# Weight splitting for a third of the later projections moved onto GpSimd DMA queues with an accumulating transfer

A Trainium2 kernel in Tile, reviewed for correctness before it was run.

## The reference

~~~python
import jax, jax.numpy as jnp
from jax import lax
import numpy as np
D_MODEL = 2048
BATCH = 1
SEQ = 256
DEPTH = 2
CHUNK = 64
N_MIXERS = 2
N_HGRN_LAYERS = (DEPTH + 1) // 2
N_GMLP_LAYERS = DEPTH // 2
HGRN_EXPAND = 128
HGRN_HEADS = D_MODEL // HGRN_EXPAND
FORGET_DIM = HGRN_HEADS * HGRN_EXPAND
HGRN_HEAD_V = D_MODEL // HGRN_HEADS
HGRN_IN_WIDTH = 2 * FORGET_DIM + 2 * D_MODEL
GMLP_BLOCK = 128
GMLP_HALF = D_MODEL
GMLP_GROUPS = 16
GMLP_GROUP_DIM = GMLP_HALF // GMLP_GROUPS
D_FF = 4 * D_MODEL
NORM_EPS = 1e-6
kernel_name = "hgrn2_gmlp_interleaved_trunk"
def rms_norm(x, gain):
    xf = x.astype(jnp.float32)
    y = xf * lax.rsqrt(jnp.mean(xf * xf, axis=-1, keepdims=True) + NORM_EPS)
    return (y * gain.astype(jnp.float32)).astype(x.dtype)
def layer_norm(x, gain, bias):
    xf = x.astype(jnp.float32)
    mu = jnp.mean(xf, axis=-1, keepdims=True)
    xc = xf - mu
    y = xc * lax.rsqrt(jnp.mean(xc * xc, axis=-1, keepdims=True) + NORM_EPS)
    return (y * gain.astype(jnp.float32) + bias.astype(jnp.float32)).astype(x.dtype)
def hgrn2_mixer(h, w_in, w_out, g_norm, lb):
    B, S, _ = h.shape
    proj = h @ w_in
    q, f, i, g = jnp.split(proj, [FORGET_DIM, 2 * FORGET_DIM, 2 * FORGET_DIM + D_MODEL], axis=-1)
    q = jax.nn.silu(q.astype(jnp.float32))
    forget = lb + (1.0 - lb) * jax.nn.sigmoid(f.astype(jnp.float32))
    k = 1.0 - forget
    log_f = jnp.log(forget)
    v = i.astype(jnp.float32)
    nc = S // CHUNK
    def to_chunks(t, d):
        return t.reshape(B, nc, CHUNK, HGRN_HEADS, d).transpose(1, 0, 3, 2, 4)
    qc = to_chunks(q, HGRN_EXPAND)
    kc = to_chunks(k, HGRN_EXPAND)
    gc = to_chunks(log_f, HGRN_EXPAND)
    vc = to_chunks(v, HGRN_HEAD_V)
    causal = jnp.tril(jnp.ones((CHUNK, CHUNK), dtype=bool))
    def step(state, inp):
        q_t, k_t, g_t, v_t = inp
        b = jnp.cumsum(g_t, axis=2)
        o_inter = jnp.einsum('bhtd,bhde->bhte', q_t * jnp.exp(b), state)
        rel = b[:, :, :, None, :] - b[:, :, None, :, :]
        decay = jnp.exp(jnp.where(causal[:, :, None], rel, -jnp.inf))
        scores = jnp.einsum('bhtd,bhtsd,bhsd->bhts', q_t, decay, k_t)
        o = o_inter + jnp.einsum('bhts,bhse->bhte', scores, v_t)
        b_last = b[:, :, -1:, :]
        new_state = (jnp.exp(b_last[:, :, 0, :])[..., None] * state
                     + jnp.einsum('bhsd,bhse->bhde', k_t * jnp.exp(b_last - b), v_t))
        return new_state, o
    state0 = jnp.zeros((B, HGRN_HEADS, HGRN_EXPAND, HGRN_HEAD_V), jnp.float32)
    _, o = lax.scan(step, state0, (qc, kc, gc, vc))
    o = o.transpose(1, 0, 3, 2, 4).reshape(B, S, HGRN_HEADS, HGRN_HEAD_V)
    o = o * lax.rsqrt(jnp.mean(o * o, axis=-1, keepdims=True) + NORM_EPS) * g_norm.astype(jnp.float32)
    gate = jax.nn.silu(g.astype(jnp.float32)).reshape(B, S, HGRN_HEADS, HGRN_HEAD_V)
    o = (o * gate).reshape(B, S, D_MODEL).astype(h.dtype)
    return o @ w_out
def gmlp_mixer(h, w_in, w_out, ln_gain, ln_bias, w_spatial, b_spatial):
    B, S, _ = h.shape
    z = jax.nn.gelu(h @ w_in, approximate=False)
    u, v = jnp.split(z, 2, axis=-1)
    v = layer_norm(v, ln_gain, ln_bias)
    nb = S // GMLP_BLOCK
    v = v.reshape(B, nb, GMLP_BLOCK, GMLP_GROUPS, GMLP_GROUP_DIM)
    chunk_id = jnp.arange(GMLP_BLOCK) // CHUNK
    mask = chunk_id[None, :] <= chunk_id[:, None]
    w = jnp.where(mask[None], w_spatial, 0)
    mixed = jnp.einsum('gts,bnsgc->bntgc', w, v) + b_spatial.T[None, None, :, :, None]
    out = u * mixed.reshape(B, S, GMLP_HALF)
    return out @ w_out
def sq_relu_mlp(h, w1, w2):
    a = jax.nn.relu(h @ w1)
    return (a * a) @ w2
def setup_inputs(seed: int = 0) -> dict:
    key = jax.random.key(seed)
    ks = jax.random.split(key, 16)
    f32 = jnp.float32
    nrm = lambda k, shape, scale: jax.random.normal(k, shape, f32) * scale
    return {
        "x": nrm(ks[0], (BATCH, SEQ, D_MODEL), 1.0),
        "norm_mix": 1.0 + nrm(ks[1], (DEPTH, D_MODEL), 0.05),
        "norm_mlp": 1.0 + nrm(ks[2], (DEPTH, D_MODEL), 0.05),
        "final_norm": 1.0 + nrm(ks[3], (D_MODEL,), 0.05),
        "hgrn_w_in": nrm(ks[4], (N_HGRN_LAYERS, D_MODEL, HGRN_IN_WIDTH), D_MODEL ** -0.5),
        "hgrn_w_out": nrm(ks[5], (N_HGRN_LAYERS, D_MODEL, D_MODEL), D_MODEL ** -0.5),
        "hgrn_g_norm": 1.0 + nrm(ks[6], (N_HGRN_LAYERS, HGRN_HEAD_V), 0.05),
        "hgrn_lb_logits": nrm(ks[7], (DEPTH + 1, FORGET_DIM), 0.5),
        "gmlp_w_in": nrm(ks[8], (N_GMLP_LAYERS, D_MODEL, 2 * GMLP_HALF), D_MODEL ** -0.5),
        "gmlp_w_out": nrm(ks[9], (N_GMLP_LAYERS, GMLP_HALF, D_MODEL), GMLP_HALF ** -0.5),
        "gmlp_ln_gain": 1.0 + nrm(ks[10], (N_GMLP_LAYERS, GMLP_HALF), 0.05),
        "gmlp_ln_bias": nrm(ks[11], (N_GMLP_LAYERS, GMLP_HALF), 0.02),
        "gmlp_w_spatial": nrm(ks[12], (N_GMLP_LAYERS, GMLP_GROUPS, GMLP_BLOCK, GMLP_BLOCK), GMLP_BLOCK ** -0.5),
        "gmlp_b_spatial": 1.0 + nrm(ks[13], (N_GMLP_LAYERS, GMLP_GROUPS, GMLP_BLOCK), 0.1),
        "mlp_w1": nrm(ks[14], (DEPTH, D_MODEL, D_FF), D_MODEL ** -0.5),
        "mlp_w2": nrm(ks[15], (DEPTH, D_FF, D_MODEL), D_FF ** -0.5),
    }
def reference(x, norm_mix, norm_mlp, final_norm, hgrn_w_in, hgrn_w_out, hgrn_g_norm,
              hgrn_lb_logits, gmlp_w_in, gmlp_w_out, gmlp_ln_gain, gmlp_ln_bias,
              gmlp_w_spatial, gmlp_b_spatial, mlp_w1, mlp_w2):
    lb_table = jnp.cumsum(jax.nn.softmax(hgrn_lb_logits.astype(jnp.float32), axis=0), axis=0)
    h = x
    for i in range(DEPTH):
        j = i // N_MIXERS
        hn = rms_norm(h, norm_mix[i])
        if i % N_MIXERS == 0:
            mix = hgrn2_mixer(hn, hgrn_w_in[j], hgrn_w_out[j], hgrn_g_norm[j], lb_table[i])
        else:
            mix = gmlp_mixer(hn, gmlp_w_in[j], gmlp_w_out[j], gmlp_ln_gain[j], gmlp_ln_bias[j],
                             gmlp_w_spatial[j], gmlp_b_spatial[j])
        h = h + mix.astype(h.dtype)
        h = h + sq_relu_mlp(rms_norm(h, norm_mlp[i]), mlp_w1[i], mlp_w2[i]).astype(h.dtype)
    return rms_norm(h, final_norm)
_drawn_inputs = setup_inputs
def setup_inputs(seed=0):
    import zlib
    import numpy as np
    out = dict(_drawn_inputs(seed))
    spreads = {}
    factors = {'gmlp_ln_gain': 3.694, 'gmlp_ln_bias': 8.0}
    for name, (base, spread) in spreads.items():
        noise = np.random.default_rng([zlib.crc32(name.encode()), seed]).standard_normal(out[name].shape)
        drawn = base * np.exp(spread * noise) if base else spread * noise
        out[name] = __import__('jax').numpy.asarray(drawn.astype(out[name].dtype))
    for name, factor in factors.items():
        out[name] = (out[name] * factor).astype(out[name].dtype)
    return out
~~~

## The kernel before

This version passed the check below.

~~~python
from contextlib import ExitStack, nullcontext
import concourse.bass as bass
import concourse.tile as tile
from concourse import mybir
from concourse._compat import with_exitstack
from concourse.masks import make_identity
F32 = mybir.dt.float32
FR = mybir.dt.float32r
U8 = mybir.dt.uint8
AF = mybir.ActivationFunctionType
ALU = mybir.AluOpType
PSUM = bass.MemoryType.PSUM
P = 128
T = 256
D = 2048
KT = D // P
NP = KT // 2
FF = 8192
EPS = 1e-6
ECAP = 2.0e9
WARM = 7
PRIO_EV = 100
PRIO = 50
def f32(ap):
    return ap.bitcast(F32)
@with_exitstack
def trunk(ctx: ExitStack, tc: tile.TileContext, x, norm_mix, norm_mlp, final_norm, hgrn_w_in, hgrn_w_out,
          hgrn_g_norm, hgrn_lb_logits, gmlp_w_in, gmlp_w_out, gmlp_ln_gain, gmlp_ln_bias, gmlp_w_spatial,
          gmlp_b_spatial, mlp_w1, mlp_w2, level_masks, out):
    nc = tc.nc
    V, S, G, M = nc.vector, nc.scalar, nc.gpsimd, nc.tensor
    cp = ctx.enter_context(tc.tile_pool(name="cp", bufs=1))
    rawp = ctx.enter_context(tc.tile_pool(name="rawp", bufs=3))
    wtp = ctx.enter_context(tc.tile_pool(name="wtp", bufs=5))
    evp = ctx.enter_context(tc.tile_pool(name="evp", bufs=2))
    psw = ctx.enter_context(tc.tile_pool(name="psw", bufs=2, space=PSUM))
    pss = ctx.enter_context(tc.tile_pool(name="pss", bufs=4, space=PSUM))
    def bank(name):
        return pss.tile([P, 512], F32, tag="ps", name=name)
    ident = cp.tile([P, P], F32, name="ident")
    make_identity(nc, ident)
    ones = cp.tile([P, P], F32, name="ones")
    G.memset(ones, 1.0)
    onesr = cp.tile([P, P], FR, name="onesr")
    V.tensor_copy(onesr, ones)
    epsc = cp.tile([P, 1], F32, name="epsc")
    G.memset(epsc, EPS)
    mhalf = cp.tile([P, 4], F32, name="mhalf")
    G.memset(mhalf, -0.5)
    mone = cp.tile([P, 4], F32, name="mone")
    G.memset(mone, -1.0)
    hT = [cp.tile([P, 2, T], F32, name=f"hT{i}") for i in range(NP)]
    S1 = [cp.tile([P, 2, 512], FR, name=f"s1_{i}") for i in range(NP)]
    S2 = [cp.tile([P, 2, 512], FR, name=f"s2_{i}") for i in range(NP)]
    specs = []
    def add(w, r0, cols, width=256):
        for c in cols:
            specs.append((w, r0, c * width, width))
    for hp in range(NP):
        for s in (1, 0, 2, 3):
            specs.append((hgrn_w_in[0], 0, s * D + hp * 256, 256))
    add(hgrn_w_out[0], 0, range(8))
    for g in range(4):
        add(mlp_w1[0], 0, range(g * 8, g * 8 + 8))
        add(mlp_w2[0], g * D, range(8))
    add(gmlp_w_in[0], 0, range(4, 8), 512)
    add(gmlp_w_in[0], 0, range(8))
    add(gmlp_w_out[0], 0, range(8))
    for g in range(4):
        add(mlp_w1[1], 0, range(g * 8, g * 8 + 8))
        if g < 3:
            add(mlp_w2[1], g * D, range(4), 512)
        else:
            add(mlp_w2[1], g * D, range(3), 512)
            add(mlp_w2[1], g * D, range(6, 8))
    ready = {}
    state = {"load": 0, "use": 0}
    def load_part(n, raw, k0, k1):
        w, r0, c0, width = specs[n]
        kr = 2048 // width
        nc.sync.dma_start(
            out=raw[:, k0 % kr:k0 % kr + k1 - k0, :],
            in_=w[r0 + k0 * P:r0 + k1 * P, c0:c0 + width].rearrange("(k p) n -> p k n", p=P))
    def raw_tile(n, c):
        raw = rawp.tile([P, 2048], F32, tag="raw", name=f"raw{n}_{c}")
        return raw.rearrange("p (k n) -> p k n", n=specs[n][3])
    def split_weights(n, raw, q, parts=1):
        width = specs[n][3]
        kw = 1024 // width
        wt = wtp.tile([P, 2048], FR, tag="wt", name=f"wt{n}_{q}").rearrange("p (k n) -> p k n", k=kw)
        src = raw[:, kw * (q % 2):kw * (q % 2) + kw, :]
        with tc.high_priority(offset=PRIO if n > 1 else 0):
            for i in range(parts):
                kk = slice(i * kw // parts, (i + 1) * kw // parts)
                S.copy(wt[:, kk, 0:width], src[:, kk, :])
                V.tensor_tensor(wt[:, kk, width:2 * width], src[:, kk, :], f32(wt[:, kk, 0:width]), op=ALU.subtract)
        ready.setdefault(n, []).append(wt)
    def prefetch():
        n = state["load"]
        if n >= len(specs):
            return
        state["load"] = n + 1
        kr = 2048 // specs[n][3]
        for c in range(KT // kr):
            raw = raw_tile(n, c)
            load_part(n, raw, kr * c, kr * c + kr)
            for q in range(2):
                split_weights(n, raw, 2 * c + q)
    def take():
        n = state["use"]
        state["use"] = n + 1
        while state["load"] <= n + 1 and state["load"] < len(specs):
            prefetch()
        return ready.pop(n), psw.tile([P, 2, 512], F32, tag="pw", name=f"pw{n}")
    def mm_feat(pt, wts, xs, ks=range(KT)):
        for k in ks:
            wt = wts[k // 4][:, k % 4, :]
            xk = xs[k // 2][:, k % 2, :]
            for n in range(2):
                M.matmul(pt[:, n, :], lhsT=wt[:, n * P:(n + 1) * P], rhs=xk, start=(k == 0), stop=False)
                M.matmul(pt[:, n, 256:512], lhsT=wt[:, 256 + n * P:256 + (n + 1) * P], rhs=xk[:, 0:256],
                         start=False, stop=(k == KT - 1))
    def mm_tok(pt, wts, xs):
        for k in range(KT):
            wt = wts[k // 4][:, k % 4, :]
            xk = xs[k // 2][:, k % 2, :]
            for n in range(2):
                pn = pt[:, n, :]
                M.matmul(pn, lhsT=xk[:, n * P:(n + 1) * P], rhs=wt, start=(k == 0), stop=False)
                M.matmul(pn[:, 256:512], lhsT=xk[:, 256 + n * P:256 + (n + 1) * P], rhs=wt[:, 0:256],
                         start=False, stop=(k == KT - 1))
    def mm_wide(pt, wts, xs):
        for k in range(KT):
            wt = wts[k // 2][:, k % 2, :]
            xk = xs[k // 2][:, k % 2, :]
            for n in range(2):
                hi, lo = xk[:, n * P:(n + 1) * P], xk[:, 256 + n * P:256 + (n + 1) * P]
                M.matmul(pt[:, n, :], lhsT=hi, rhs=wt[:, 0:512], start=(k == 0), stop=False)
                M.matmul(pt[:, n, :], lhsT=hi, rhs=wt[:, 512:1024], start=False, stop=False)
                M.matmul(pt[:, n, :], lhsT=lo, rhs=wt[:, 0:512], start=False, stop=(k == KT - 1))
    def evac(pt, name, dst=None, tag="z", R=None):
        tb = evp.tile([P, 2, T], F32, tag="tb", name=f"tb_{name}")
        if dst is None:
            dst = evp.tile([P, 2, T], F32, tag=tag, name=f"z_{name}")
        with tc.high_priority(offset=PRIO_EV):
            S.copy(tb, pt[:, :, 256:512])
            V.tensor_tensor(dst, pt[:, :, 0:256], tb, op=ALU.add)
        if R is not None:
            V.tensor_tensor(dst, dst, R.unsqueeze(1).to_broadcast([P, 2, T]), op=ALU.mult)
        return dst
    def evac_tok(pt, name, dst, col):
        tb = evp.tile([P, 2, T], F32, tag="tb", name=f"tb_{name}")
        for j in range(2):
            with tc.high_priority(offset=PRIO_EV):
                S.activation(tb[:, j, :], pt[:, j, 256:512], AF.Copy, scale=col[:, j:j + 1])
                V.scalar_tensor_tensor(dst[:, j, :], pt[:, j, 0:256], col[:, j:j + 1], tb[:, j, :],
                                       op0=ALU.mult, op1=ALU.add)
    def split(dst, src):
        S.copy(dst[:, :, 0:256], src)
        V.tensor_tensor(dst[:, :, 256:512], src, f32(dst[:, :, 0:256]), op=ALU.subtract)
    def gained(dst, src, col):
        tg = late2.tile([P, 2, T], F32, tag="a", name="tg")
        for j in range(2):
            G.tensor_scalar(tg[:, j, :], src[:, j, :], col[:, j:j + 1], None, op0=ALU.mult)
        split(dst, tg)
    masks = cp.tile([P, 5, P], U8, name="masks")
    rows0 = cp.tile([32, P], F32, name="rows0")
    rows = cp.tile([81, P], F32, name="rows")
    cols0 = cp.tile([P, 32], F32, name="cols0")
    cols = cp.tile([P, 81], F32, name="cols")
    if WARM:
        wps = bank("wps")
        for i in range(WARM):
            M.matmul(wps[:, 0:P], lhsT=ones, rhs=ones, start=True, stop=True)
    warm = cp.tile([P, 1], F32, name="warm")
    S.activation(warm, epsc, AF.Exp)
    R0 = cp.tile([P, T], F32, name="R0")
    r0c = cp.tile([P, 2], F32, name="r0c")
    with tc.tile_pool(name="x0", bufs=1) as x0, tc.tile_pool(name="x1", bufs=2) as x1:
        xt = [x0.tile([P, 2, 512], F32, name=f"xt{c}") for c in range(4)]
        ssp = x0.tile([P, 2, 4], F32, name="ssp")
        nc.scalar.dma_start(out=rows0, in_=norm_mix.rearrange("l (k p) -> (l k) p", p=P))
        raws = [[raw_tile(0, 0), raw_tile(0, 1)],
                [raw_tile(1, 0), x0.tile([P, 8, 256], F32, name="raw1_1")]]
        for c in range(4):
            for h in range(2 if c == 0 else 1):
                w = 256 if c == 0 else 512
                nc.sync.dma_start(out=xt[c][:, :, h * w:(h + 1) * w],
                                  in_=x[0, :, c * 512 + h * w:c * 512 + (h + 1) * w].rearrange("(a p) d -> p a d", p=P))
                if c == 0:
                    load_part(0, raws[0][0], 2 * h, 2 * h + 2)
            for n in range(2):
                if n or c:
                    load_part(n, raws[n][c // 2], 4 * c, 4 * c + 4)
        pw = [psw.tile([P, 2, 512], F32, tag="pw", name=f"pw{n}") for n in range(2)]
        pc = bank("pc0")
        M.transpose(pc[:, 0:32], rows0, ident[0:32, 0:32])
        V.tensor_copy(cols0, pc[:, 0:32])
        for c in range(4):
            for i in (2 * c, 2 * c + 1):
                pt = bank(f"xT{i}")
                for k in range(2):
                    o = (2 * i + k) % 4
                    for j in range(2):
                        M.transpose(pt[:, k * T + j * P:k * T + (j + 1) * P], xt[c][:, j, o * P:(o + 1) * P], ident)
                for k in range(2):
                    g = cols0[:, 2 * i + k:2 * i + k + 1]
                    ptk = pt[:, k * T:(k + 1) * T]
                    S.activation(S1[i][:, k, 0:256], ptk, AF.Copy, scale=g)
                    V.scalar_tensor_tensor(S1[i][:, k, 256:512], ptk, g, f32(S1[i][:, k, 0:256]),
                                           op0=ALU.mult, op1=ALU.subtract)
                if i % 2:
                    S.copy(hT[i].rearrange("p a t -> p (a t)"), pt)
                else:
                    V.tensor_copy(hT[i].rearrange("p a t -> p (a t)"), pt)
            for n in range(2):
                split_weights(n, raws[n][c // 2], c, parts=1 if c or n else 2)
                mm_feat(pw[n], ready[n], S1, range(4 * c, 4 * c + 4))
        state["load"] = state["use"] = 2
        nc.sync.dma_start(out=rows[0:32, :], in_=norm_mlp.rearrange("l (k p) -> (l k) p", p=P))
        nc.sync.dma_start(out=rows[32:80, :], in_=hgrn_lb_logits.rearrange("l (k p) -> (l k) p", p=P))
        nc.sync.dma_start(out=rows[80:81, :], in_=hgrn_g_norm)
        mf32 = x0.tile([P, 5, P], F32, name="mf32")
        nc.sync.dma_start(out=mf32, in_=level_masks.rearrange("l p t -> p l t"))
        G.tensor_copy(masks, mf32)
        pc = bank("pc")
        M.transpose(pc[:, 0:81], rows, ident[0:81, 0:81])
        V.tensor_copy(cols, pc[:, 0:81])
        for c in range(4):
            for j in range(2):
                junk = x1.tile([P, 512], F32, tag="junk", name=f"junk{c}{j}")
                if j:
                    V.scalar_tensor_tensor(junk, xt[c][:, j, :], 1.0, xt[c][:, j, :], op0=ALU.mult, op1=ALU.mult,
                                           accum_out=ssp[:, j, c:c + 1])
                else:
                    S.activation(junk, xt[c][:, j, :], AF.Square, accum_out=ssp[:, j, c:c + 1])
        s2 = x0.tile([P, 2, 2], F32, name="s2")
        V.tensor_tensor(s2, ssp[:, :, 0:2], ssp[:, :, 2:4], op=ALU.add)
        ms = x0.tile([P, 2], F32, name="ms")
        V.tensor_tensor(ms, s2[:, :, 0], s2[:, :, 1], op=ALU.add)
        V.tensor_scalar(ms, ms, 1.0 / D, EPS, op0=ALU.mult, op1=ALU.add)
        G.tensor_tensor(r0c, ms, mhalf[:, 0:2], op=ALU.pow)
    def spread(R, col, name):
        pq = bank(f"pb_{name}")
        for j in range(2):
            dg = evp.tile([P, P], F32, tag="dg", name=f"dg_{name}{j}")
            V.tensor_scalar(dg, ident, col[:, j:j + 1], None, op0=ALU.mult)
            M.matmul(pq[:, j * P:(j + 1) * P], lhsT=ones, rhs=dg, start=True, stop=True)
        S.copy(R, pq[:, 0:T])
    lbw = cp.tile([P, 6, KT], F32, name="lbw")
    lg = cols[:, 32:80].rearrange("p (l h) -> p l h", l=3)
    V.tensor_tensor(lbw[:, 0, :], lg[:, 0, :], lg[:, 1, :], op=ALU.max)
    V.tensor_tensor(lbw[:, 0, :], lbw[:, 0, :], lg[:, 2, :], op=ALU.max)
    for l in range(3):
        V.tensor_tensor(lbw[:, 1 + l, :], lg[:, l, :], lbw[:, 0, :], op=ALU.subtract)
    S.activation(lbw[:, 1:4, :], lbw[:, 1:4, :], AF.Exp)
    V.tensor_tensor(lbw[:, 4, :], lbw[:, 1, :], lbw[:, 2, :], op=ALU.add)
    V.tensor_tensor(lbw[:, 4, :], lbw[:, 4, :], lbw[:, 3, :], op=ALU.add)
    V.reciprocal(lbw[:, 5, :], lbw[:, 4, :])
    lb = cp.tile([P, KT], F32, name="lb")
    V.tensor_tensor(lb, lbw[:, 1, :], lbw[:, 5, :], op=ALU.mult)
    a4 = cp.tile([P, KT], F32, name="a4")
    V.tensor_scalar(a4, lb, -0.25, 0.25, op0=ALU.mult, op1=ALU.add)
    ma4 = cp.tile([P, KT], F32, name="ma4")
    V.tensor_scalar(ma4, a4, -1.0, None, op0=ALU.mult)
    gn2 = cp.tile([P, 1], F32, name="gn2")
    V.tensor_scalar(gn2, cols[:, 80:81], 0.5, None, op0=ALU.mult)
    with tc.tile_pool(name="hg", bufs=1) as hg, tc.tile_pool(name="hg2", bufs=2) as hg2:
        reset = hg.tile([P, 8, 64], F32, name="reset")
        G.memset(reset, 1.0)
        G.memset(reset[:, :, 0:1], 0.0)
        Pm = [hg.tile([P, 2, 3, P], F32, name=f"Pm{i}") for i in range(2)]
        for t in Pm:
            G.memset(t, 0.0)
        def wide(pool, tag, name):
            return pool.tile([P, 2, T], F32, tag=tag, name=f"{tag}_{name}")
        def flat(t):
            return t.rearrange("p a t -> p (a t)")
        for hp in range(NP):
            h0 = 2 * hp
            if hp:
                wts, pt = take()
                mm_feat(pt, wts, S1)
            else:
                pt = pw[0]
                prefetch()
                spread(R0, r0c, "a")
            zf = evac(pt, f"f{hp}", R=R0)
            e = wide(hg, "e", hp)
            S.activation(e, zf, AF.Exp, scale=-1.0)
            V.tensor_scalar(flat(e), flat(e), ECAP, None, op0=ALU.min)
            thf = wide(hg, "thf", hp)
            S.activation(thf, zf, AF.Tanh, scale=0.5)
            l1 = wide(hg, "l1", hp)
            l2 = wide(hg, "gx", f"l2_{hp}")
            with tc.high_priority(offset=PRIO_EV):
                for j in range(2):
                    S.activation(l1[:, j, :], e[:, j, :], AF.Ln, scale=lb[:, h0 + j:h0 + j + 1], bias=1.0)
                ln = S.activation(l2, e, AF.Ln, bias=1.0)
            if hp:
                pending(ln)
            V.tensor_tensor(l1, l1, l2, op=ALU.subtract)
            c = wide(hg, "c", hp)
            V.tensor_tensor_scan(flat(c), reset.rearrange("p a b -> p (a b)"), flat(l1), 0.0,
                                 op0=ALU.mult, op1=ALU.add)
            k = wide(hg, "k", hp)
            for j in range(2):
                V.tensor_scalar(k[:, j, :], thf[:, j, :], ma4[:, h0 + j:h0 + j + 1], a4[:, h0 + j:h0 + j + 1],
                                op0=ALU.mult, op1=ALU.add)
            if hp:
                wts, pt = take()
                mm_feat(pt, wts, S1)
            else:
                pt = pw[1]
            zq = evac(pt, f"q{hp}", R=R0)
            thq = wide(hg, "thf", f"q{hp}")
            S.activation(thq, zq, AF.Tanh, scale=0.5)
            q = wide(hg, "q", hp)
            V.scalar_tensor_tensor(flat(q), flat(thq), 1.0, flat(zq), op0=ALU.add, op1=ALU.mult)
            Gs = []
            for h in (32, 16, 8):
                dl = wide(hg2, "dl", f"{hp}_{h}")
                cv = flat(c).rearrange("p (b j i) -> p b j i", j=2, i=h)
                dv = flat(dl).rearrange("p (b j i) -> p b j i", j=2, i=h)
                nb = 256 // h
                ref = cv[:, :, 0, h - 1:h].to_broadcast([P, nb, h])
                V.tensor_tensor(dv[:, :, 0, :], ref, cv[:, :, 0, :], op=ALU.subtract)
                V.tensor_tensor(dv[:, :, 1, :], cv[:, :, 1, :], ref, op=ALU.subtract)
                S.activation(dl, dl, AF.Exp)
                gl = wide(hg2, "gl", f"{hp}_{h}")
                gv = flat(gl).rearrange("p (b j i) -> p b j i", j=2, i=h)
                for j, src in ((0, k), (1, q)):
                    sv = flat(src).rearrange("p (b j i) -> p b j i", j=2, i=h)
                    V.tensor_tensor(gv[:, :, j, :], dv[:, :, j, :], sv[:, :, j, :], op=ALU.mult)
                Gs.append((gl, gl))
            dd = wide(hg2, "dl", f"{hp}_d")
            cv = flat(c).rearrange("p (b i) -> p b i", i=8)
            V.tensor_tensor(flat(dd).rearrange("p (b i) -> p b i", i=8), cv,
                            cv[:, :, 3:4].to_broadcast([P, 64, 8]), op=ALU.subtract)
            qd = wide(hg, "qd", hp)
            kd = wide(hg, "kd", hp)
            S.activation(qd, dd, AF.Exp)
            S.activation(kd, dd, AF.Exp, scale=-1.0)
            V.tensor_tensor(qd, qd, q, op=ALU.mult)
            V.tensor_tensor(kd, kd, k, op=ALU.mult)
            Gs.append((kd, qd))
            de = wide(hg2, "dl", f"{hp}_e")
            c8 = flat(c).rearrange("p (b i) -> p b i", i=64)
            V.tensor_tensor(flat(de).rearrange("p (b i) -> p b i", i=64), c8[:, :, 63:64].to_broadcast([P, 8, 64]),
                            c8, op=ALU.subtract)
            ek = wide(hg, "l1", f"ek{hp}")
            S.activation(ek, de, AF.Exp)
            eq = wide(hg, "e", f"eq{hp}")
            S.activation(eq, c, AF.Exp)
            def ch(t):
                return t.rearrange("p a (m i) -> p a m i", i=64)
            g64 = wide(hg, "g64", hp)
            V.tensor_tensor(ch(g64)[:, :, 0::2, :], ch(ek)[:, :, 0::2, :], ch(k)[:, :, 0::2, :], op=ALU.mult)
            V.tensor_tensor(ch(g64)[:, :, 1::2, :], ch(eq)[:, :, 1::2, :], ch(q)[:, :, 1::2, :], op=ALU.mult)
            Gs.append((g64, g64))
            gx = wide(hg, "gx", hp)
            V.tensor_tensor(ch(gx)[:, :, 0::3, :], ch(g64)[:, :, 0::3, :],
                            ch(eq)[:, :, 1:3, 63:64].to_broadcast([P, 2, 2, 64]), op=ALU.mult)
            V.tensor_tensor(ch(gx)[:, :, 1, :], ch(ek)[:, :, 1, :], ch(k)[:, :, 1, :], op=ALU.mult)
            V.tensor_tensor(ch(gx)[:, :, 2, :], ch(eq)[:, :, 2, :], ch(q)[:, :, 2, :], op=ALU.mult)
            pm = Pm[hp % 2]
            for li, (kl, ql) in enumerate(Gs):
                sc = bank(f"sc{hp}_{li}")
                scv = sc.rearrange("p (a b t) -> p a b t", a=2, b=2)
                for j in range(2):
                    for b in range(2):
                        M.matmul(scv[:, j, b, :], lhsT=kl[:, j, b * P:(b + 1) * P], rhs=ql[:, j, b * P:(b + 1) * P],
                                 start=True, stop=True)
                V.copy_predicated(pm[:, :, 0::2, :],
                                  masks[:, li:li + 1, :].unsqueeze(1).to_broadcast([P, 2, 2, P]), scv)
            sx = bank(f"sx{hp}")
            sxv = sx.rearrange("p (a t) -> p a t", a=4)
            for j in range(2):
                M.matmul(sxv[:, j, :], lhsT=gx[:, j, 0:P], rhs=gx[:, j, P:T], start=True, stop=True)
            S.copy(pm[:, :, 1, :], sxv[:, 0:2, :])
            wts, pt = take()
            mm_tok(pt, wts, S1)
            v = wide(hg2, "v", hp)
            evac_tok(pt, f"i{hp}", v, r0c)
            po = bank(f"po{hp}")
            pov = po.rearrange("p (a t) -> p a t", a=2)
            for j in range(2):
                M.matmul(pov[:, j, :], lhsT=v[:, 0, j * P:(j + 1) * P], rhs=pm[:, j, 0:2, :], start=True, stop=False)
                M.matmul(pov[:, j, P:T], lhsT=v[:, 1, j * P:(j + 1) * P], rhs=pm[:, j, 2, :], start=False, stop=True)
            o2 = wide(hg, "e", f"o2_{hp}")
            S.activation(o2, pov, AF.Square)
            pn = bank(f"pn{hp}")
            o2s = hg.tile([P, 2, 512], FR, tag="o2s", name=f"o2s{hp}")
            S.copy(o2s[:, 0, :], flat(o2))
            V.tensor_tensor(o2s[:, 1, :], flat(o2), f32(o2s[:, 0, :]), op=ALU.subtract)
            for j in range(2):
                M.matmul(pn, lhsT=onesr, rhs=o2s[:, j, :], start=(j == 0), stop=(j == 1))
            wts, pt = take()
            mm_feat(pt, wts, S1)
            zg = evac(pt, f"g{hp}", R=R0)
            sg = wide(hg, "sg", hp)
            S.activation(sg, zg, AF.Tanh, scale=0.5)
            V.scalar_tensor_tensor(flat(sg), flat(sg), 1.0, flat(zg), op0=ALU.add, op1=ALU.mult)
            def norm(ln=None, hp=hp, po=po, pn=pn, sg=sg):
                rs = wide(hg, "qd", f"rs{hp}")
                with tc.issue_after(ln.ins) if ln is not None else nullcontext(), tc.high_priority(offset=PRIO_EV):
                    S.activation(flat(rs), pn, AF.Ln, scale=1.0 / P, bias=epsc)
                S.activation(rs, rs, AF.Exp, scale=-0.5)
                on = wide(hg, "kd", f"on{hp}")
                V.scalar_tensor_tensor(flat(on), po, gn2, flat(rs), op0=ALU.mult, op1=ALU.mult)
                V.tensor_tensor(on, on, sg, op=ALU.mult)
                split(S2[hp], on)
            pending = norm
        pending()
    late = ctx.enter_context(tc.tile_pool(name="late", bufs=1))
    late2 = ctx.enter_context(tc.tile_pool(name="late2", bufs=2))
    class Stats:
        def __init__(self, name):
            self.name = name
            self.acc = late.tile([P, 2, T], F32, tag="ssacc", name=f"ss_{name}")
        def put(self, i):
            if i == 0:
                S.activation(self.acc, hT[0], AF.Square)
            else:
                sq = late2.tile([P, 2, T], F32, tag="a", name=f"sq_{self.name}{i}")
                S.activation(sq, hT[i], AF.Square)
                G.tensor_tensor(self.acc, self.acc, sq, op=ALU.add)
        def column(self, power):
            tot = late.tile([P, T], F32, tag="sstot", name=f"tot_{self.name}")
            G.tensor_tensor(tot, self.acc[:, 0, :], self.acc[:, 1, :], op=ALU.add)
            pq = bank(f"pq_{self.name}")
            for j in range(2):
                M.matmul(pq[:, j:j + 1], lhsT=tot[:, j * P:(j + 1) * P], rhs=ones[:, 0:1], start=True, stop=True)
            m = late.tile([P, 2], F32, name=f"m_{self.name}")
            V.tensor_scalar(m, pq[:, 0:2], 1.0 / D, EPS, op0=ALU.mult, op1=ALU.add)
            col = late.tile([P, 2], F32, name=f"col_{self.name}")
            G.tensor_tensor(col, m, power[:, 0:2], op=ALU.pow)
            return col
    def out_proj(stats, gain0):
        for i in range(NP):
            wts, pt = take()
            mm_feat(pt, wts, S2)
            y = evac(pt, f"op{i}")
            V.tensor_tensor(hT[i], hT[i], y, op=ALU.add)
            stats.put(i)
            gained(S1[i], hT[i], cols[:, gain0 + 2 * i:gain0 + 2 * i + 2])
    def ff_in():
        for i in range(NP):
            wts, pt = take()
            mm_feat(pt, wts, S1)
            z = evac(pt, f"ff{i}")
            a = late2.tile([P, 2, T], F32, tag="a", name=f"a{i}")
            V.scalar_tensor_tensor(a.rearrange("p a t -> p (a t)"), z.rearrange("p a t -> p (a t)"), 0.0,
                                   z.rearrange("p a t -> p (a t)"), op0=ALU.max, op1=ALU.mult)
            split(S2[i], a)
    st = Stats("c")
    out_proj(st, 0)
    st_c = st
    R2 = late.tile([P, T], F32, name="R2")
    st = Stats("d")
    ym = tc.tile_pool(name="ym", bufs=1)
    yacc = ym.__enter__().tile([P, NP, 2, T], F32, name="yacc")
    for g in range(4):
        ff_in()
        if g == 0:
            spread(R2, st_c.column(mone), "c")
        for i in range(NP):
            wts, pt = take()
            mm_feat(pt, wts, S2)
            if g == 0:
                evac(pt, f"w2_{g}_{i}", dst=yacc[:, i])
            else:
                y = evac(pt, f"w2_{g}_{i}")
                V.tensor_tensor(yacc[:, i], yacc[:, i], y, op=ALU.add)
            if g == 3:
                y2 = late2.tile([P, 2, T], F32, tag="a", name=f"y2_{i}")
                V.tensor_tensor(y2, yacc[:, i], R2.unsqueeze(1).to_broadcast([P, 2, T]), op=ALU.mult)
                V.tensor_tensor(hT[i], hT[i], y2, op=ALU.add)
                st.put(i)
                gained(S1[i], hT[i], cols0[:, 16 + 2 * i:16 + 2 * i + 2])
    ym.__exit__(None, None, None)
    R1 = late.tile([P, T], F32, name="R1")
    with tc.tile_pool(name="gm", bufs=1) as gm, tc.tile_pool(name="gm2", bufs=2) as gm2:
        vt = gm.tile([P, 2, D], F32, name="vt")
        ws = vt[:, 0, :].rearrange("p (g s) -> p g s", g=KT)
        nc.sync.dma_start(out=ws, in_=gmlp_w_spatial[0].rearrange("g t s -> t g s"))
        bb = gm.tile([P, KT, P], F32, name="bb")
        nc.sync.dma_start(out=bb.rearrange("p g t -> p (g t)"),
                          in_=gmlp_b_spatial.rearrange("o g t -> o (g t)").partition_broadcast(P))
        wsT = gm.tile([P, KT, P], F32, name="wsT")
        for g4 in range(4):
            pb = bank(f"wsT{g4}")
            for g in range(4):
                M.transpose(pb[:, g * P:(g + 1) * P], ws[:, g4 * 4 + g, :], ident)
            S.copy(wsT[:, g4 * 4:g4 * 4 + 4, :].rearrange("p g t -> p (g t)"), pb)
        G.memset(wsT[64:128, :, 0:64], 0.0)
        bst = gm.tile([P, 2, 4, 6], F32, name="bst")
        for i in range(4):
            wts, pt = take()
            mm_wide(pt, wts, S1)
            if i == 0:
                r1c = st.column(mhalf)
            if i == 1:
                spread(R1, r1c, "d")
            for j in range(2):
                vs = vt[:, j, i * 512:(i + 1) * 512]
                with tc.high_priority(offset=PRIO_EV):
                    S.activation(vs, pt[:, j, :], AF.Gelu, scale=r1c[:, j:j + 1])
                V.bn_stats(bst[:, j, i, :], vs)
        mv = gm.tile([P, 2, 2], F32, name="mv")
        for j in range(2):
            V.bn_aggr(mv[:, j, :], bst[:, j].rearrange("p a b -> p (a b)"))
        vr = gm.tile([P, 2], F32, name="vr")
        V.tensor_scalar(vr, mv[:, :, 1], EPS, None, op0=ALU.add)
        lr = gm.tile([P, 2], F32, name="lr")
        G.tensor_tensor(lr, vr, mhalf[:, 0:2], op=ALU.pow)
        for i in range(NP):
            gb = gm2.tile([P, 2, 256], F32, tag="gb", name=f"gb{i}")
            nc.sync.dma_start(out=gb[:, 0, :], in_=gmlp_ln_gain[:, i * 256:(i + 1) * 256].partition_broadcast(P))
            nc.sync.dma_start(out=gb[:, 1, :], in_=gmlp_ln_bias[:, i * 256:(i + 1) * 256].partition_broadcast(P))
            sl = vt[:, :, i * 256:(i + 1) * 256]
            for j in range(2):
                V.tensor_scalar(sl[:, j, :], sl[:, j, :], mv[:, j, 0:1], lr[:, j:j + 1],
                                op0=ALU.subtract, op1=ALU.mult)
            V.tensor_tensor(sl, sl, gb[:, 0:1, :].to_broadcast([P, 2, 256]), op=ALU.mult)
            V.tensor_tensor(sl, sl, gb[:, 1:2, :].to_broadcast([P, 2, 256]), op=ALU.add)
        for i in range(NP):
            wts, pt = take()
            mm_feat(pt, wts, S1)
            z = evac(pt, f"u{i}", R=R1)
            S.activation(z, z, AF.Gelu)
            pm = bank(f"mix{i}")
            pmv = pm.rearrange("p (a b t) -> p a b t", a=2, b=2)
            for j in range(2):
                g = 2 * i + j
                for b in range(2):
                    M.matmul(pmv[:, j, b, :], lhsT=vt[:, b, g * P:(g + 1) * P], rhs=wsT[:, g, :],
                             start=True, stop=True)
            mx = late2.tile([P, 2, T], F32, tag="a", name=f"mx{i}")
            V.tensor_tensor(mx.rearrange("p a (b t) -> p a b t", b=2), pmv,
                            bb[:, 2 * i:2 * i + 2, :].unsqueeze(2).to_broadcast([P, 2, 2, P]), op=ALU.add)
            V.tensor_tensor(z, z, mx, op=ALU.mult)
            split(S2[i], z)
    st = Stats("e")
    out_proj(st, 16)
    fin = ctx.enter_context(tc.tile_pool(name="fin", bufs=1))
    fin2 = ctx.enter_context(tc.tile_pool(name="fin2", bufs=2))
    ht = fin.tile([P, 2, D], F32, name="ht")
    for i in range(NP):
        for k in range(2):
            pb = bank(f"hTT{i}{k}")
            for j in range(2):
                M.transpose(pb[:, j * P:(j + 1) * P], hT[i][:, k, j * P:(j + 1) * P], ident)
            o = (2 * i + k) * P
            S.copy(ht[:, :, o:o + P], pb[:, 0:T].rearrange("p (a d) -> p a d", a=2))
    fnb = fin.tile([P, D], F32, name="fnb")
    nc.sync.dma_start(out=fnb, in_=final_norm.rearrange("(o d) -> o d", o=1).partition_broadcast(P))
    ssf = fin.tile([P, 2, 5], F32, name="ssf")
    pre = fin.tile([P, 2], F32, name="pre")
    mf = fin.tile([P, 2], F32, name="mf")
    rf = fin.tile([P, 2], F32, name="rf")
    def normed(hs, c0, width, i, j):
        jk = fin2.tile([P, 512], F32, tag="jk", name=f"jk{i}{j}")
        S.activation(jk[:, 0:width], hs, AF.Square, accum_out=ssf[:, j, i:i + 1])
        V.tensor_tensor(hs, hs, fnb[:, c0:c0 + width], op=ALU.mult)
    def wide_rows(pt, g, i):
        for j in range(2):
            hs = ht[:, j, i * 512:(i + 1) * 512]
            with tc.high_priority(offset=PRIO_EV):
                V.scalar_tensor_tensor(hs, pt[:, j, :], r2c[:, j:j + 1], hs, op0=ALU.mult, op1=ALU.add)
            if g == 3:
                normed(hs, i * 512, 512, i, j)
    def last_rows(pj, wts, i, j):
        for k in range(KT):
            wt = wts[k // 4][:, k % 4, :]
            xk = S2[k // 2][:, k % 2, :]
            hi, lo = xk[:, j * P:(j + 1) * P], xk[:, 256 + j * P:256 + (j + 1) * P]
            M.matmul(pj, lhsT=hi, rhs=wt[:, 0:256], start=(k == 0), stop=False)
            M.matmul(pj, lhsT=hi, rhs=wt[:, 256:512], start=False, stop=False)
            M.matmul(pj, lhsT=lo, rhs=wt[:, 0:256], start=False, stop=(k == KT - 1))
        c0 = 1536 + (i - 3) * 256
        hs = ht[:, j, c0:c0 + 256]
        V.scalar_tensor_tensor(hs, pj, r2c[:, j:j + 1], hs, op0=ALU.mult, op1=ALU.add)
        normed(hs, c0, 256, i, j)
    def finish(j):
        V.tensor_tensor(mf[:, j:j + 1], ssf[:, j, 4:5], pre[:, j:j + 1], op=ALU.add)
        V.tensor_scalar(mf[:, j:j + 1], mf[:, j:j + 1], 1.0 / D, EPS, op0=ALU.mult, op1=ALU.add)
        G.tensor_tensor(rf[:, j:j + 1], mf[:, j:j + 1], mhalf[:, 0:1], op=ALU.pow)
        for c, w in enumerate((512, 512, 512, 512)):
            hs = ht[:, j, c * 512:(c + 1) * 512]
            if c % 2:
                S.activation(hs, hs, AF.Copy, scale=rf[:, j:j + 1])
            else:
                V.tensor_scalar(hs, hs, rf[:, j:j + 1], None, op0=ALU.mult)
            (nc.sync, nc.scalar)[c % 2].dma_start(out=out[0, j * P:(j + 1) * P, c * 512:(c + 1) * 512], in_=hs)
    for g in range(4):
        ff_in()
        if g == 0:
            r2c = st.column(mone)
        for i in range(4 if g < 3 else 3):
            wts, pt = take()
            mm_wide(pt, wts, S2)
            wide_rows(pt, g, i)
    for i in (3, 4):
        wts, pt = take()
        if i == 4:
            s2 = fin.tile([P, 2, 2], F32, name="s2")
            V.tensor_tensor(s2, ssf[:, :, 0:2], ssf[:, :, 2:4], op=ALU.add)
            V.tensor_tensor(pre, s2[:, :, 0], s2[:, :, 1], op=ALU.add)
        for j in range(2):
            pj = pt[:, 0, 0:256] if j == 0 else bank(f"plast{i}")[:, 0:256]
            last_rows(pj, wts, i, j)
            if i == 4:
                finish(j)
_INS = ["x", "norm_mix", "norm_mlp", "final_norm", "hgrn_w_in", "hgrn_w_out", "hgrn_g_norm", "hgrn_lb_logits",
        "gmlp_w_in", "gmlp_w_out", "gmlp_ln_gain", "gmlp_ln_bias", "gmlp_w_spatial", "gmlp_b_spatial",
        "mlp_w1", "mlp_w2"]
def _level_masks():
    import numpy as np
    s = np.arange(P)[:, None]
    t = np.arange(P)[None, :]
    m = [(s // (2 * h) == t // (2 * h)) & (s % (2 * h) < h) & (t % (2 * h) >= h) for h in (32, 16, 8)]
    m.append((s // 8 == t // 8) & (s <= t))
    m.append((s < 64) & (t >= 64))
    return np.stack(m).astype(np.float32)
def kernel(**inputs):
    import numpy as np
    import concourse.bacc as bacc
    from concourse.bass_utils import run_bass_kernel_spmd
    nc = bacc.Bacc("TRN2", target_bir_lowering=False, num_devices=1)
    arrays, args = {}, []
    for name in _INS:
        a = np.ascontiguousarray(inputs[name])
        arrays[f"in_{name}"] = a
        args.append(nc.dram_tensor(f"in_{name}", a.shape, mybir.dt.from_np(a.dtype), kind="ExternalInput").ap())
    lm = _level_masks()
    arrays["level_masks"] = lm
    args.append(nc.dram_tensor("level_masks", lm.shape, mybir.dt.from_np(lm.dtype), kind="ExternalInput").ap())
    args.append(nc.dram_tensor("out_0", (1, T, D), F32, kind="ExternalOutput").ap())
    with tile.TileContext(nc, schedule_with_timeline_sim=True) as tc:
        trunk(tc, *args)
    r = run_bass_kernel_spmd(nc, [arrays], core_ids=[0])
    return r.results[0]["out_0"]
~~~

## The change

The float32r hi/lo weight split costs a ScalarE copy, a VectorE subtract and an F32 staging tile for every weight block. For every third weight spec from index 40 on, the new `split_on_dma` lets a GpSimd DMA cast the block straight into the hi half of a float32r tile. ScalarE then writes the negated hi into the lo half, and a second GpSimd DMA adds the original weights onto it, leaving `w - hi`. These tiles live in their own five-slot pool, `wtd`, opened after the HGRN phase, so VectorE and the staging buffers are relieved during the MLP and gMLP phases.

~~~diff
--- before.py
+++ after.py
@@ -74,8 +74,9 @@
             add(mlp_w2[1], g * D, range(3), 512)
             add(mlp_w2[1], g * D, range(6, 8))
     ready = {}
     state = {"load": 0, "use": 0}
+    pool = {}
     def load_part(n, raw, k0, k1):
         w, r0, c0, width = specs[n]
         kr = 2048 // width
         nc.sync.dma_start(
@@ -94,13 +95,26 @@
                 kk = slice(i * kw // parts, (i + 1) * kw // parts)
                 S.copy(wt[:, kk, 0:width], src[:, kk, :])
                 V.tensor_tensor(wt[:, kk, width:2 * width], src[:, kk, :], f32(wt[:, kk, 0:width]), op=ALU.subtract)
         ready.setdefault(n, []).append(wt)
+    def split_on_dma(n):
+        w, r0, c0, width = specs[n]
+        kw = 1024 // width
+        for q in range(KT // kw):
+            wt = pool["d"].tile([P, 2048], FR, tag="wd", name=f"wd{n}_{q}").rearrange("p (k n) -> p k n", k=kw)
+            src = w[r0 + q * kw * P:r0 + (q + 1) * kw * P, c0:c0 + width].rearrange("(k p) n -> p k n", p=P)
+            G.dma_start(out=wt[:, :, 0:width], in_=src)
+            S.activation(wt[:, :, width:2 * width], f32(wt[:, :, 0:width]), AF.Copy, scale=-1.0)
+            G.dma_start(out=wt[:, :, width:2 * width], in_=src, accum_op=ALU.add)
+            ready.setdefault(n, []).append(wt)
     def prefetch():
         n = state["load"]
         if n >= len(specs):
             return
         state["load"] = n + 1
+        if n >= 40 and n % 3 == 2:
+            split_on_dma(n)
+            return
         kr = 2048 // specs[n][3]
         for c in range(KT // kr):
             raw = raw_tile(n, c)
             load_part(n, raw, kr * c, kr * c + kr)
@@ -413,8 +427,9 @@
             pending = norm
         pending()
     late = ctx.enter_context(tc.tile_pool(name="late", bufs=1))
     late2 = ctx.enter_context(tc.tile_pool(name="late2", bufs=2))
+    pool["d"] = ctx.enter_context(tc.tile_pool(name="wtd", bufs=5))
     class Stats:
         def __init__(self, name):
             self.name = name
             self.acc = late.tile([P, 2, T], F32, tag="ssacc", name=f"ss_{name}")
~~~

## The check

The check is the build for the chip, then a run in the instruction-level simulator with its race detector on. The run must end, and the outputs must be finite and agree with the reference within bounds. The ways it can end:

A. it passes
B. a data race: two accesses to the same memory (SBUF, PSUM or DRAM) that nothing orders, a PSUM bank conflict among them
C. a semaphore race: a wait that different increments can meet, or an increment or clear that is not ordered with a wait and can change what the wait sees
D. deadlock or hang: instructions wait on each other for ever, whether the build finds the cycle, the simulator stops, or the run times out
E. NaN or inf turns up in an output or on the way
F. wrong values: finite, but they differ from the reference by more than the check allows
G. a read of memory that was never written or still holds another tile's data, or an access out of bounds
H. the build refuses the kernel: no space, an operand or instruction that the hardware rules do not allow, or a check of the builder such as low-precision accumulation
I. the chip stops the program with an error

## The review, before the run

**SBUF space (highest risk).** The new line is `pool["d"] = ctx.enter_context(tc.tile_pool(name="wtd", bufs=5))`. Its one tag, `wd`, holds `[P, 2048]` FR tiles. FR is a 4-byte type, since `f32(ap)` bitcasts it without changing shape. That makes 8 KiB per slot and 40 KiB per partition, held until the kernel ends.

Per-partition budget of the pools open at the same time:
- `cp`: `hT` 8 × 2 KiB = 16, `S1` 8 × 4 = 32, `S2` 32. Identity, ones, masks, rows, `R0`, `lbw` and small columns add about 5. Total about 85 KiB.
- `rawp`: 3 × 8 = 24 KiB.
- `wtp`: 5 × 8 = 40 KiB, still at full size.
- `evp`: 2 × (2 + 2 + 0.5) = 9 KiB.
- `late`: `ssacc` 2, `sstot` 1, `R1` 1, `R2` 1 and small columns, about 5 KiB.
- `late2`: 2 × 2 = 4 KiB.

That is about 167 KiB before `wtd` and about 207 KiB with it. The Trainium skill's SBUF page gives 224 KiB active per partition on trn2, about 208 KiB of it usable after the descriptor scratch.

Later pools are opened while `wtd` is still held:
- `ym`: `yacc` is 8 × 2 × 256 × 4 = 16 KiB, giving about 223 KiB.
- `gm` and `gm2`: `vt` 16, `bb` 8, `wsT` 8, `gb` 2 × 2, plus small tiles, about 36 KiB. This gives about 243 KiB.
- `fin` and `fin2`: `ht` 16, `fnb` 8, `jk` 4, about 28 KiB. This gives about 235 KiB.

The old version peaked near 204 KiB, both in the HGRN phase (`hg` plus `hg2` is about 46 KiB over 158) and in the gMLP phase. Only about 4 KiB was free. The HGRN pools are closed before `wtd` opens, but the `ym` and `gm` phases come after it. The `gm` total exceeds even the full 224 KiB, so no doubt about the scratch carveout or padding rescues it. No existing pool was shrunk to pay for the new one.

**Pool existence at first use.** The specs are 0–31 HGRN, 32–39 `hgrn_w_out`, and 40 onward MLP and gMLP. `take()` loads one spec ahead, so the last HGRN take (31) loads 32. The first DMA-split spec is 41, loaded by take 40 in `ff_in`, after `pool["d"]` is set. No KeyError.

**Slot order in `wd`.** Narrow specs need 4 tiles. Wide specs such as 104 and 107 have `kw = 2`, so they need 8 tiles against 5 slots. The existing `wtp` pool already handles 8-tile specs with 5 slots, because the matmuls free slots in k order. No cycle is seen.

**Ordering of the three steps.** The hi DMA writes `wt[:, :, 0:width]`. ScalarE reads it and writes the other half. The accumulating DMA then reads and writes that half. All are accesses to one tile, so Tile inserts the completion waits. The two DMAs are not left to queue order. The matmuls depend on both halves.

**DMA legality.** The Trainium skill's DMA page ties casts and accumulates to the GpSimd queue and counts a float32r destination as a cast. Both transfers use `G.dma_start`. The second combines cast with accumulate, which is a lesser doubt and would also show up as a refusal.

**Shapes and indices.** `src` covers `kw * P` rows by `width` columns, rearranged to `[P, kw, width]`, and matches the destination. `KT // kw` tiles per spec match `wts[k // 4]` and `wts[k // 2]`.

**Numerics.** `-hi` is exact in float32r. Adding `w` gives `w - hi`, the same residual as before. A truncating cast would still be compensated by the residual.

**PSUM.** Unchanged: 2 × 2 banks in `psw` and 4 in `pss`.

**Least trust:** the 40 KiB `wtd` pool beside `ym` and `gm`.

A 2%, B 0.5%, C 0.5%, D 1%, E 0.5%, F 1.5%, G 0.5%, H 93%, I 0.5%.

Forecast: H.

## The result

The version was refused by the build.

~~~text
ValueError: Not enough space for pool "ym" with 16 kb per partition, max_allocated=0 in MemoryType.SB. There was 0.3125 kb per partition left
  Pool allocated at kernel.py:477
  line 656, in kernel: trunk(tc, *args)
~~~

## The repair

A later version passed the same check. Against the failing version:

~~~diff
--- before.py
+++ after.py
@@ -99,20 +99,27 @@
     def split_on_dma(n):
         w, r0, c0, width = specs[n]
         kw = 1024 // width
-        for q in range(KT // kw):
+        for q in range(3):
             wt = pool["d"].tile([P, 2048], FR, tag="wd", name=f"wd{n}_{q}").rearrange("p (k n) -> p k n", k=kw)
             src = w[r0 + q * kw * P:r0 + (q + 1) * kw * P, c0:c0 + width].rearrange("(k p) n -> p k n", p=P)
             G.dma_start(out=wt[:, :, 0:width], in_=src)
-            S.activation(wt[:, :, width:2 * width], f32(wt[:, :, 0:width]), AF.Copy, scale=-1.0)
+            with tc.high_priority(offset=PRIO):
+                S.activation(wt[:, :, width:2 * width], f32(wt[:, :, 0:width]), AF.Copy, scale=-1.0)
             G.dma_start(out=wt[:, :, width:2 * width], in_=src, accum_op=ALU.add)
             ready.setdefault(n, []).append(wt)
+    def on_dma(n):
+        return 42 <= n < 104 and n % 3 == 2
     def prefetch():
         n = state["load"]
         if n >= len(specs):
             return
         state["load"] = n + 1
-        if n >= 40 and n % 3 == 2:
-            split_on_dma(n)
+        if on_dma(n + 1):
+            split_on_dma(n + 1)
+        if on_dma(n):
+            raw = raw_tile(n, 1)
+            load_part(n, raw, 12, 16)
+            split_weights(n, raw, 3)
             return
         kr = 2048 // specs[n][3]
         for c in range(KT // kr):
@@ -428,7 +435,8 @@
         pending()
     late = ctx.enter_context(tc.tile_pool(name="late", bufs=1))
     late2 = ctx.enter_context(tc.tile_pool(name="late2", bufs=2))
-    pool["d"] = ctx.enter_context(tc.tile_pool(name="wtd", bufs=5))
+    pd = tc.tile_pool(name="wtd", bufs=3)
+    pool["d"] = pd.__enter__()
     class Stats:
         def __init__(self, name):
             self.name = name
@@ -494,6 +502,7 @@
                 st.put(i)
                 gained(S1[i], hT[i], cols0[:, 16 + 2 * i:16 + 2 * i + 2])
     ym.__exit__(None, None, None)
+    pd.__exit__(None, None, None)
     R1 = late.tile([P, T], F32, name="R1")
     with tc.tile_pool(name="gm", bufs=1) as gm, tc.tile_pool(name="gm2", bufs=2) as gm2:
         vt = gm.tile([P, 2, D], F32, name="vt")
~~~

## Which parts matter

Each of these was run through the same check:

- only the part of the repair at lines 102 to 102 (from `for q in range(KT // kw):`) of the failing version: was refused by the build ("IndexError: list index out of range /   line 656, in kernel: trunk(tc, *args) /   line 479, in trunk: ff_in()")
- only the part of the repair at lines 106 to 109 (from `S.activation(wt[:, :, width:2 * width], f32(wt[:, :, 0:width]), AF.Cop`) of the failing version: was refused by the build, as before
- only the part of the repair at lines 431 to 431 (from `pool["d"] = ctx.enter_context(tc.tile_pool(name="wtd", bufs=5))`) of the failing version: was refused by the build ("FailWithoutRetryException: tile pool 'wtd' is still open when its TileContext ends; release it before the context ends (for a tc.tile(), call free() on the tile) /   line 656, in kernel: with tile.TileContext(nc, schedule_with_timeline_sim=True) as tc:")
- the repair without its part at lines 102 to 102 (from `for q in range(KT // kw):`) of the failing version: passed the check
- the repair without its part at lines 114 to 115 (from `if n >= 40 and n % 3 == 2:`) of the failing version: was refused by the build ("IndexError: list index out of range /   line 661, in kernel: trunk(tc, *args) /   line 483, in trunk: ff_in()")
- the repair without its part at lines 497 to 497 (from `R1 = late.tile([P, T], F32, name="R1")`) of the failing version: was refused by the build ("FailWithoutRetryException: tile pool 'wtd' is still open when its TileContext ends; release it before the context ends (for a tc.tile(), call free() on the tile) /   line 663, in kernel: with tile.TileContext(nc, schedule_with_timeline_sim=True) as tc:")

## Why

**The fault.** The cause is `pool["d"] = ctx.enter_context(tc.tile_pool(name="wtd", bufs=5))`. Its one tag, `wd`, holds `[P, 2048]` tiles of a 4-byte type. Each slot is 8 KiB per partition, so five slots are 40 KiB. `ctx` keeps the pool open until `trunk` ends, and no other pool was made smaller.

**The arithmetic.** `cp`, `rawp`, `wtp`, `evp`, `late` and `late2` are open beside `wtd` when `ym` is entered. The message says that 0.3125 kb was left. `yacc` is `[P, NP, 2, T]` in F32, which is 8 × 2 × 256 × 4 bytes, or the 16 kb that the message names.

Without `wtd`, 40.3125 KiB would be left, so `ym` fitted in the version before. If the limit is about 208 KiB, the other pools hold about 167.7 KiB, which matches a count of their tiles.

`ym` is only the first pool that fails to fit. `gm` and `gm2` need a little over 36 KiB: `vt` 16, `bb` 8, `wsT` 8, `gb` 2 × 2, and small tiles. They fit in 40.3125 KiB, but not in 0.3125.

The space check does not fire at the line that opens the pool. The run with only `for q in range(3):` reached `ff_in()` at line 479, past the `ym` line 477, before it stopped on an IndexError. When exactly the check fires is not shown.

**What removes it.** Three pieces work together.
- `pd = tc.tile_pool(name="wtd", bufs=3)` cuts the pool to 24 KiB. That leaves 16.3125 KiB, and `ym` takes 16. Four slots would leave 8.3125, too little (not run).
- `pd.__exit__(None, None, None)` after `ym` closes returns the 24 KiB before `gm` opens. Held open, even three slots would leave 16.3 KiB against 36 by this count; the two builds that held them open were refused for the open pool instead, with no word on space.
- The `n < 104` in `on_dma` keeps DMA splitting inside the first MLP. Specs 0–31 are the HGRN input, 32–39 its output, 40–103 the first MLP, and 104 is the first gMLP block. Without that bound, later specs would ask the closed pool for tiles.

This is a cure: less memory is held, and for a shorter time.

**What the part runs show.**
- The repair without its line 102 passed. Each DMA-split spec then takes four `wd` tiles from three slots, and a fifth entry in `ready` is never indexed, since `k // 4` is at most 3. Splitting the work three tiles to one is therefore not part of the cure.
- The priority change, run with the `on_dma` definition that nothing then calls, was refused as before, so it does not cure the lack of space.
- `range(3)` alone, and the repair without lines 114–115, both gave an IndexError. Three tiles per spec need the new code in `prefetch` to append the fourth. These runs show that coupling and say nothing of space.
- The pool change alone, and the repair without the exit, were refused because `wtd` was still open when its context ended. A pool entered by hand must be exited. These runs do not show whether the space would have sufficed.

**Not settled.** No run isolates `bufs=3` with the exit and the bound alone. The smallest repair the evidence suggests keeps `range(KT // kw)` and the old direct call, takes three slots, closes the pool after `ym`, and limits the condition to `n < 104` (not run). The earlier issue through `on_dma(n + 1)` and the lower bound 42 have no run of their own. DMA splitting of the 512-wide gMLP specs was never built to the end.

## On a chip

The limit is real, although no program was built to reach the chip. By the Trainium skill's SBUF page a partition has 224 KiB, about 208 KiB of it usable: the tile count gives about 224 KiB in the `ym` phase, which would run into the descriptor scratch, and about 244 KiB in the gMLP phase, more than exists.

## The review in hindsight

The forecast was right, in letter and cause. The deciding step was to add up every pool open at once and then walk forward to the pools opened while `wtd` was still held: "That is about 167 KiB before `wtd` and about 207 KiB with it", followed by `ym` at "about 223 KiB". The message's 0.3125 kb left fits that sum against a limit of 208.

Checking the `gm` total against the full 224 KiB meant that the forecast did not hang on the exact carveout. Noting that the HGRN pools close before `wtd` opens but `ym` and `gm` do not was what separated a pool that looks affordable where it opens from one that is not.

The review also cleared the combined cast and accumulate only as "a lesser doubt". The repaired version passes with those same two DMAs on 256-wide blocks, so on such blocks they are not a cause of refusal.

## What to carry to other kernels

When a change adds a tile pool, multiply its slots by the largest tile of each tag and add that to every pool open at the same time, including those opened later while it is still held. On trn2, compare the sum with about 208 KiB per partition. A pool tied to the whole kernel's exit stack costs its space in every later phase. Closing it early works only if no later code still asks it for tiles, and a pool entered by hand must be exited before its context ends.
